# A change to a kernel

A Trainium2 kernel in Tile. Each change is traced through the code before it is run; then its result is given, and at the end why.

## The inputs

From the reference program:

~~~python
D_MODEL = 1024
BATCH = 1
SEQ = 512
DEPTH = 4
N_MIXERS = 4
N_CONV_LAYERS = (DEPTH + 3) // 4
N_HGRN_LAYERS = (DEPTH + 2) // 4
N_MLSTM_LAYERS = (DEPTH + 1) // 4
N_SB_LAYERS = DEPTH // 4
D_FF = 2816
FFN_CONV = 3
CONV_WIDTH = 31
HGRN_EXPAND = 128
HGRN_HEADS = D_MODEL // HGRN_EXPAND
HGRN_FDIM = HGRN_HEADS * HGRN_EXPAND
HGRN_VDIM = D_MODEL // HGRN_HEADS
HGRN_CHUNK = 32
MLSTM_INNER = 2 * D_MODEL
MLSTM_HEADS = 4
MLSTM_HDIM = MLSTM_INNER // MLSTM_HEADS
MLSTM_CONV = 4
MLSTM_QKV_BLOCK = 4
MLSTM_CHUNK = 64
SB_HEADS = 16
SB_HDIM = D_MODEL // SB_HEADS
SB_BLOCK = 128
DN_ALPHA = (2.0 * DEPTH) ** 0.25
DN_BETA = (8.0 * DEPTH) ** -0.25
LN_EPS = 1e-5
RMS_EPS = 1e-6
kernel_name = 'hybrid_interleaved_conditioned_trunk'
~~~

The reference program's inputs, by name, type and shape:

~~~text
x: float32 [1, 512, 1024]
c: float32 [1, 1024]
ada_w: float32 [4, 1024, 6144]
ada_b: float32 [4, 6144]
post_ln_g: float32 [4, 2, 1024]
post_ln_b: float32 [4, 2, 1024]
ffn_w_up: float32 [4, 1024, 5632]
ffn_conv_w: float32 [4, 3, 5632]
ffn_conv_b: float32 [4, 5632]
ffn_w_down: float32 [4, 2816, 1024]
cc_w_pw1: float32 [1, 1024, 2048]
cc_b_pw1: float32 [1, 2048]
cc_dw_w: float32 [1, 31, 1024]
cc_dw_b: float32 [1, 1024]
cc_ln_g: float32 [1, 1024]
cc_ln_b: float32 [1, 1024]
cc_w_pw2: float32 [1, 1024, 1024]
cc_b_pw2: float32 [1, 1024]
hg_lb_logits: float32 [4, 1024]
hg_w_in: float32 [1, 1024, 4096]
hg_norm_g: float32 [1, 128]
hg_w_out: float32 [1, 1024, 1024]
ml_w_up: float32 [1, 1024, 4096]
ml_conv_w: float32 [1, 4, 2048]
ml_conv_b: float32 [1, 2048]
ml_w_q: float32 [1, 512, 4, 4]
ml_w_k: float32 [1, 512, 4, 4]
ml_w_v: float32 [1, 512, 4, 4]
ml_w_gates: float32 [1, 6144, 8]
ml_b_gates: float32 [1, 8]
ml_norm_g: float32 [1, 2048]
ml_skip: float32 [1, 2048]
ml_w_down: float32 [1, 2048, 1024]
sb_w_qkv: float32 [1, 1024, 3072]
sb_w_out: float32 [1, 1024, 1024]
~~~

## The kernel

This version passes the check below. Parts that the changes do not touch are left out, as marked.

~~~python
import math
from contextlib import ExitStack, contextmanager
import numpy as np
import concourse.bass as bass
import concourse.tile as tile
from concourse import mybir
from concourse._compat import with_exitstack
F32 = mybir.dt.float32
F32R = mybir.dt.float32r
AF = mybir.ActivationFunctionType
ALU = mybir.AluOpType
PSUM = bass.MemoryType.PSUM
P = 128
D = 1024
T = 512
KD = D // P
NT = T // P
DEPTH = 4
D_FF = 2816
NF = D_FF // P
ALPHA = (2.0 * DEPTH) ** 0.25
LN_EPS = 1e-5
RMS_EPS = 1e-6
I32 = mybir.dt.int32
CONV_W = 31
CONV_G = 7
CONV_PE = 4 * CONV_G
# ... lines 28 to 37 stand in the diff
CB = 4
FB = 4
WBUFS = 3
TAIL = 3
HEAD = 3
C_CONVW, C_CONVB, C_ADAB, C_PG, C_PB, C_MIX = 0, 132, 176, 224, 240, 256
def pack_up(w):
    k, n = w.shape
    return w.reshape(k // P, P, n // P, P).transpose(2, 1, 0, 3).reshape(n // P, P, (k // P) * P)
def pack_down(w):
    k, n = w.shape
    a = w.reshape(k // (2 * P), 2, P, n // T, T)
    return a.transpose(3, 0, 2, 1, 4).reshape((n // T) * (k // (2 * P)), P, 2 * T)
def cols(v):
    return v.reshape(-1, P).T
def pack(inp):
    a = {k: np.asarray(v) for k, v in inp.items()}
    o = {}
    o["x"] = a["x"].reshape(T, D)
    o["c"] = a["c"].reshape(1, D)
    o["ident"] = np.eye(P, dtype=np.float32)
    for i in range(DEPTH):
        o[f"ada{i}"] = a["ada_w"][i].T.reshape(48, P, D)
        mix = []
        if i == 0:
            o["cpar"] = np.concatenate([cols(a["cc_b_pw1"][0]), cols(a["cc_dw_w"][0].reshape(-1)), cols(a["cc_dw_b"][0]),
                                        cols(a["cc_ln_g"][0]), cols(a["cc_ln_b"][0])], axis=1)
        elif i == 1:
            mix = [cols(a["hg_lb_logits"].reshape(-1))]
        elif i == 2:
            mix = [cols(a["ml_conv_w"][0].reshape(-1)), cols(a["ml_conv_b"][0]), cols(a["ml_norm_g"][0]),
                   cols(a["ml_skip"][0])]
        par = np.concatenate(
            [cols(a["ffn_conv_w"][i].reshape(-1)), cols(a["ffn_conv_b"][i]), cols(a["ada_b"][i]),
             cols(a["post_ln_g"][i].reshape(-1)), cols(a["post_ln_b"][i].reshape(-1))] + mix, axis=1)
        o[f"par{i}"] = par
        o[f"png{i}"] = a["post_ln_g"][i]
        o[f"pnb{i}"] = a["post_ln_b"][i]
        o[f"fup{i}"] = pack_up(a["ffn_w_up"][i])
        o[f"fdn{i}"] = pack_down(a["ffn_w_down"][i])
    o["pw1"] = pack_up(a["cc_w_pw1"][0])
    o["pw2"] = pack_down(a["cc_w_pw2"][0])
    o["bpw2"] = a["cc_b_pw2"]
    dw = np.zeros((CONV_PE, D), np.float32)
    dw[:] = a["cc_dw_w"][0][CONV_W - CONV_PE:]
    o["dwpe"] = dw.reshape(CONV_G, 4, KD, 4, 32).transpose(1, 4, 2, 0, 3).reshape(P, KD * CONV_G * 4)
    o["m4"] = np.tile(np.eye(32, dtype=np.float32), (4, 1))
    w = a["hg_w_in"][0]
    o["hqf"] = pack_up(w[:, :2 * D])
    o["hv"] = pack_down(w[:, 2 * D:3 * D])
    o["hg"] = pack_up(w[:, 3 * D:])
# ... lines 89 to 110 left out
    o["sqk"] = pack_up(w[:, :2 * D])
    o["sv"] = pack_down(w[:, 2 * D:])
# ... lines 113 to 117 left out
class Trunk:
    def __init__(self, ctx, tc, ins, out):
        self.ctx, self.tc, self.nc, self.ins, self.out = ctx, tc, tc.nc, ins, out
        nc = self.nc
        E = ctx.enter_context
        self.const = E(tc.tile_pool(name="const", bufs=1))
        self.wp = E(tc.tile_pool(name="wp", bufs=2))
        self.xp = E(tc.tile_pool(name="xp", bufs=1))
        self.sp = E(tc.tile_pool(name="sp", bufs=2))
        self.ps = E(tc.tile_pool(name="ps", bufs=1, space=PSUM))
# ... lines 128 to 136 left out
        self.sbc = self.const.tile([P, D], F32, name="sbc")
        cb = self.wp.tile([P, D], F32, tag="raw", bufs=3, name="cb")
        nc.sync.dma_start(out=cb, in_=ins["c"].broadcast_to([P, D]))
        nc.scalar.activation(out=self.sbc, in_=cb, func=AF.Silu)
        self.X = [self.xp.tile([P, D], F32, name=f"X{t}") for t in range(NT)]
        self.par = {}
# ... lines 143 to 149 left out
        self.late = 0
# ... lines 151 to 155 left out
    def begin_layer(self, i):
        nc = self.nc
        w = self.ins[f"par{i}"].shape[1]
        par = self.sp.tile([P, 368], F32, tag="par", name=f"par{i}")
        nc.sync.dma_start(out=par[:, :w], in_=self.ins[f"par{i}"])
        self.par[i] = par
        ab = self.sp.tile([P, 48], F32, tag="adab", name=f"adab{i}")
        nc.vector.tensor_copy(ab, par[:, C_ADAB:C_ADAB + 48])
        nc.vector.tensor_scalar(out=ab[:, 8:24], in0=ab[:, 8:24], scalar1=1.0, scalar2=None, op0=ALU.add)
        nc.vector.tensor_scalar(out=ab[:, 32:48], in0=ab[:, 32:48], scalar1=1.0, scalar2=None, op0=ALU.add)
# ... lines 166 to 171 left out
        for j in js:
            self.ada_q.append((i, j, ab, ac))
    def ada_unit(self, pool, bufs):
        nc = self.nc
        i, j, ab, ac = self.ada_q.pop(0)
        raw = pool.tile([P, D], F32, tag="araw", bufs=bufs, name=f"ada{i}_{j}")
        nc.sync.dma_start(out=raw, in_=self.ins[f"ada{i}"][j])
        nc.vector.tensor_tensor_reduce(out=raw, in0=raw, in1=self.sbc, scale=1.0, scalar=ab[:, j:j + 1],
                                       op0=ALU.mult, op1=ALU.add, accum_out=ac[:, j:j + 1])
    def fill(self, n=1):
        for _ in range(n):
            if self.apool is not None and self.ada_q:
# ... lines 184 to 186 left out
    def behind(self):
        with ExitStack() as es:
            for z in self.chain or ():
                es.enter_context(self.tc.issue_after(z.ins))
# ... lines 191 to 195 left out
    def unit(self, w, u, name, gate=None, rowc=None, pool=None, bufs=WBUFS, prio=WPRIO, into=None):
        nc = self.nc
        pool = pool or self.wp
        with self.tc.high_priority(offset=prio):
            raw = self.wp.tile([P, D], F32, tag="raw", bufs=3, name=f"r_{name}_{u}")
            nc.sync.dma_start(out=raw, in_=w[u])
            if gate is not None:
                r = raw.rearrange("p (a c) -> p a c", a=2)
                gr = gate.rearrange("p (a c) -> p a c", a=1).broadcast_to([P, 2, T])
                if rowc is None:
                    nc.vector.tensor_tensor(out=r, in0=r, in1=gr, op=ALU.mult)
                else:
                    nc.vector.scalar_tensor_tensor(out=r, in0=r, scalar=rowc, in1=gr, op0=ALU.mult, op1=ALU.mult)
            return self.parts(raw, f"{name}_{u}", pool, bufs, into)
    def parts(self, raw, name, pool=None, bufs=WBUFS, into=None):
        nc = self.nc
        pool = pool or self.wp
        tile_ = into or (lambda tag, nm: pool.tile([P, D], F32R, tag=tag, bufs=bufs, name=nm))
        hi = tile_("whi", f"wh_{name}")
# ... lines 215 to 218 left out
    def bank(self, name, tag="mm"):
        b = self.turn[tag].pop(0)
        self.turn[tag].append(b)
        return self.ps.tile([P, T], F32, tag=f"bank{b}", name=name)
    @contextmanager
    def together(self, *ready):
        traced = self.nc.cur_bb.bb.instructions
        n = len(traced)
        with self.tc.manual_schedule(engines={mybir.EngineType.PE}), self.tc.high_priority(offset=GPRIO):
# ... lines 228 to 234 left out
    def up_mm(self, ps, hl, c0, c1, ks=range(KD)):
# ... lines 236 to 241 left out
    def up_head(self, w, us, name):
        hl = {}
        for u in us:
            hl[u] = self.unit(w, u, name)
            self.pre[u] = self.bank(f"p_{name}_{u}")
# ... lines 247 to 249 left out
        self.late = 3
    def up(self, w, u, name, fills=1):
        if u in self.pre:
            ps = self.pre.pop(u)
        else:
            if self.late:
                self.late -= 1
# ... lines 257 to 260 left out
            ps = self.bank(f"p_{name}_{u}")
# ... lines 262 to 264 left out
    def ring(self, pool, src, name, keep=False, slots=None):
        nc = self.nc
        memo = {}
        def act(k, h):
            key = k if keep else (k, h)
            if key not in memo:
                with self.tc.high_priority(offset=WPRIO):
                    if slots:
                        ah, al = slots(k)
                    else:
                        ah = pool.tile([P, T], F32R, tag="ah", bufs=8, name=f"{name}h{k}_{h}")
                        al = pool.tile([P, T], F32R, tag="al", bufs=8, name=f"{name}l{k}_{h}")
# ... lines 277 to 281 left out
    def down(self, w, nk, act, name, halves, evict, head=0, tail=0, gate=None, rowc=None, early=0, turn=None, spare=None):
        npair = nk // 2
        def load(h, kp, into=None):
            return self.unit(w, h * npair + kp, name, None if gate is None else gate[:, h * T:(h + 1) * T], rowc, into=into)
# ... lines 286 to 293 left out
        if early:
            hls = [load(0, kp) for kp in range(early)]
            for t0 in (0, 2):
                banks = [self.bank(f"pe_{name}_{t0 + t}") for t in range(2)]
# ... lines 298 to 303 left out
        for h in range(halves):
            banks = [self.bank(f"p_{name}_{h}_{t}") for t in range(NT)]
# ... lines 306 to 318 left out
            hls = [load(h, kp, spare if kp > npair - nt else None) for kp in range(npair - nt, npair)]
# ... lines 320 to 323 left out
    def down_late(self, w, nk, act, name, evict, early, bridge, gate=None, rowc=None, spare=None):
# ... lines 325 to 327 left out
        def load(h, kp, into=None):
            return self.unit(w, h * npair + kp, name, None if gate is None else gate[:, h * T:(h + 1) * T], rowc, into=into)
# ... lines 330 to 337 left out
        for h, kps in early:
            hls = [load(h, kp) for kp in kps]
            for t0 in (0, 2):
                banks = [self.bank(f"pe_{name}_{h}_{t0 + t}") for t in range(2)]
# ... lines 342 to 355 left out
        hls = [[load(h, kp, spare if (h, kp) in last else None) for kp in left[h]] for h in range(2)]
# ... lines 357 to 362 left out
    def gate_rows(self, ep, i, which, tag="tr"):
        nc = self.nc
        gc = self.adac[i][:, (16 if which == 0 else 40):]
        gb = ep.tile([P, D], F32, name=f"gate{i}_{which}")
        if not (which == 1 and i):
            for q in range(2):
                dg = self.sp.tile([P, T], F32, tag="u", bufs=4, name=f"dg{i}_{which}_{q}")
# ... lines 370 to 372 left out
                ps = self.bank(f"gb{i}_{which}_{q}", tag)
# ... lines 374 to 376 left out
        name = f"dg{i}_{which}"
        raw = self.wp.tile([P, D], F32, tag="raw", bufs=3, name=f"r_{name}")
# ... lines 379 to 382 left out
        for q in range(2):
            ps = self.bank(f"gb{i}_{which}_{q}", tag)
# ... lines 385 to 388 left out
    def post_rows(self, i, which, tile):
        nc = self.nc
        rows = []
        for n in ("png", "pnb"):
            r = tile(f"{n}{i}_{which}")
            nc.sync.dma_start(out=r, in_=self.ins[f"{n}{i}"][which:which + 1, :].broadcast_to([P, D]))
            rows.append(r)
        return rows
    def settle(self):
        nc = self.nc
        if self.due is None:
            return
        g, b = self.post_rows(*self.due, lambda n: self.wp.tile([P, D], F32, tag="raw", bufs=3, name=n))
        self.due = None
        for t in range(NT):
            nc.vector.tensor_tensor(out=self.X[t], in0=self.X[t], in1=g, op=ALU.mult)
            nc.vector.tensor_tensor(out=self.X[t], in0=self.X[t], in1=b, op=ALU.add)
    def mod_cols(self, i, which, prev):
# ... lines 407 to 409 left out
        sc = ac[:, (8 if which == 0 else 32):][:, :KD]
        if prev is None:
            return sc, sh
# ... lines 413 to 415 left out
        GB = self.sp.tile([P, 2 * KD], F32, tag="GB", name=f"GB{i}_{which}")
        nc.vector.tensor_tensor(out=GB[:, :KD], in0=g, in1=sc, op=ALU.mult)
        nc.vector.tensor_tensor(out=GB[:, KD:], in0=b, in1=sc, op=ALU.mult)
        nc.vector.tensor_tensor(out=GB[:, KD:], in0=GB[:, KD:], in1=sh, op=ALU.add)
        return GB[:, :KD], GB[:, KD:]
    def new_h(self, name):
        self.hh = self.xp.tile([P, KD, T], F32R, tag="hh", name=f"hh_{name}")
        self.hl = self.xp.tile([P, KD, T], F32R, tag="hl", name=f"hl_{name}")
    def make_h(self, n, t, G, B, name):
        nc = self.nc
        ts_ = slice(t * P, (t + 1) * P)
        for q in range(2):
            ps = self.trbank(f"tr_{name}_{t}_{q}")
# ... lines 429 to 431 left out
            hf = self.sp.tile([P, 4, P], F32, tag="u", bufs=4, name=f"hf_{name}_{t}_{q}")
            for j in range(4):
# ... lines 434 to 437 left out
                else:
                    nc.vector.tensor_scalar(out=hf[:, j, :], in0=ps[:, j * P:(j + 1) * P], scalar1=G[:, k:k + 1],
                                            scalar2=B[:, k:k + 1], op0=ALU.mult, op1=ALU.add)
# ... lines 441 to 444 left out
    def first_h(self, i, w=None, us=(), name=None):
        nc, tc = self.nc, self.tc
        G, B = self.mod_cols(i, 0, None)
        self.new_h("first")
        with tc.tile_pool(name="start", bufs=1, side="right", reuse_waits="tile") as st:
            hl = []
            for u in us:
                self.pre[u] = self.bank(f"p_{name}_{u}")
            for k in range(KD):
# ... lines 454 to 464 left out
                if k < len(us):
                    hl.append(self.unit(w, us[k], name, pool=st, bufs=len(us), prio=0))
                    self.up_mm(self.pre[us[k]], hl[k], 0, T, range(k + 1))
    def sub_end(self, ep, i, which, nxt, bias=None, gate=None, due=True):
        nc = self.nc
        name = f"{i}{which}"
        assert self.due is None or not due
        if gate is None:
            gate = self.gate_rows(ep, i, which)
        if nxt is None:
            pg, pb = self.post_rows(i, which, lambda n: ep.tile([P, D], F32, name=n))
# ... lines 476 to 478 left out
        if bias is not None:
            nc.vector.tensor_tensor(out=bias, in0=bias, in1=gate, op=ALU.mult)
            for t in range(NT):
                nc.vector.scalar_tensor_tensor(out=self.X[t], in0=self.X[t], scalar=ALPHA, in1=bias, op0=ALU.mult, op1=ALU.add)
            alpha = 1.0
        if nxt is not None:
            G, B = self.mod_cols(nxt[0], nxt[1], (i, which))
        st = {}
        begun = set()
        def evict(h, t, ps, partial=False):
            hs = slice(h * T, (h + 1) * T)
            a = 1.0 if (h, t) in begun else alpha
            if partial:
                begun.add((h, t))
                nc.vector.scalar_tensor_tensor(out=self.X[t][:, hs], in0=self.X[t][:, hs], scalar=a, in1=ps,
                                               op0=ALU.mult, op1=ALU.add)
                return
            if h == 0:
                st[t] = self.sp.tile([P, 2, 6], F32, tag="st", bufs=4, name=f"st_{name}_{t}")
            X = self.X[t]
            nc.vector.scalar_tensor_tensor(out=X[:, hs], in0=X[:, hs], scalar=a, in1=ps, op0=ALU.mult, op1=ALU.add)
# ... lines 500 to 503 left out
            if nxt is None:
                for q in range(2):
# ... lines 506 to 508 left out
                    nc.vector.scalar_tensor_tensor(out=X[:, hs], in0=X[:, hs], scalar=mv[:, 2:3], in1=pb[:, hs],
                                                   op0=ALU.mult, op1=ALU.add)
# ... lines 511 to 516 left out
        return gate, evict
    def rstd(self, st, name):
# ... lines 519 to 521 left out
        nc.vector.tensor_scalar(out=mv[:, 1:2], in0=mv[:, 1:2], scalar1=LN_EPS, scalar2=None, op0=ALU.add)
# ... lines 523 to 526 left out
    def normalise(self, o, x, mv, split=True):
        nc = self.nc
        for q in range(2):
            hs = slice(q * T, (q + 1) * T)
            if q == 0 and split:
                nc.vector.tensor_scalar(out=o[:, hs], in0=x[:, hs], scalar1=mv[:, 2:3], scalar2=mv[:, 3:4],
                                        op0=ALU.mult, op1=ALU.add)
            else:
                nc.scalar.activation(out=o[:, hs], in_=x[:, hs], func=AF.Identity, scale=mv[:, 2:3], bias=mv[:, 3:4])
    def conformer(self, nxt):
# ... lines 537 to 545 left out
        with tc.tile_pool(name="cf", bufs=1, reuse_waits="tile") as op, ExitStack() as es, \
                tc.tile_pool(name="cd", bufs=1, space=bass.MemoryType.DRAM) as dr:
            par = op.tile([P, 288], F32, name="cpar")
            nc.sync.dma_start(out=par, in_=ins["cpar"])
            tm = op.tile([P, NT, D], F32, name="tm")
            st = [op.tile([P, KD, 6], F32, name=f"cst{t}") for t in range(NT)]
            cf = es.enter_context(tc.tile_pool(name="cg", bufs=1, reuse_waits="tile"))
# ... lines 553 to 566 left out
            for j in range(KD):
# ... lines 568 to 573 left out
                nc.vector.scalar_tensor_tensor(out=u[:, pad:pad + T], in0=pa, scalar=bp1(j), in1=sg, op0=ALU.add, op1=ALU.mult)
# ... lines 575 to 591 left out
                nc.vector.tensor_scalar(out=o, in0=u[:, :T], scalar1=dww(0, j), scalar2=dwb(j), op0=ALU.mult, op1=ALU.add)
                for tap in range(1, nd):
                    nc.vector.scalar_tensor_tensor(out=o, in0=u[:, tap:tap + T], scalar=dww(tap, j), in1=o,
                                                   op0=ALU.mult, op1=ALU.add)
                nc.vector.tensor_tensor(out=o, in0=pc, in1=o, op=ALU.add)
# ... lines 597 to 599 left out
            es.close()
            cf = es.enter_context(tc.tile_pool(name="ch", bufs=1, reuse_waits="tile"))
# ... lines 602 to 606 left out
            for j in range(KD):
# ... lines 608 to 610 left out
                v = cf.tile([P, T], F32, tag="us", bufs=3, name=f"cs{j}")
                nc.scalar.activation(out=v, in_=ps, func=AF.Silu, scale=lng(j), bias=lnb(j))
                us.append(v)
            bias = cf.tile([P, D], F32, name="bpw2")
            nc.sync.dma_start(out=bias, in_=ins["bpw2"].broadcast_to([P, D]))
            gate, evict = self.sub_end(cf, i, 0, nxt, bias)
            act = self.ring(cf, us, "cu", keep=True)
            self.down(ins["pw2"], KD, act, "pw2", 2, evict, tail=TAIL, gate=gate,
                      spare=lambda tag, nm: cf.tile([P, D], F32R, tag="tw", bufs=4, name=nm))
    def hgrn(self, nxt):
        nc, tc, ins = self.nc, self.tc, self.ins
        i = 1
        H = KD
        par = self.par[i]
        with tc.tile_pool(name="hg", bufs=1, reuse_waits="tile") as op, ExitStack() as es:
            og = [op.tile([P, T], F32, name=f"og{k}") for k in range(H)]
            ng = op.tile([P, 1], F32, name="hng")
            nc.sync.dma_start(out=ng, in_=ins["hng"])
            vs = es.enter_context(ExitStack())
            vp = vs.enter_context(tc.tile_pool(name="hv", bufs=1, side="right", reuse_waits="tile"))
            hp = es.enter_context(tc.tile_pool(name="hh", bufs=1, reuse_waits="tile"))
            rst = hp.tile([P, T], F32, name="rst")
            nc.sync.dma_start(out=rst, in_=ins["rst"])
            msk = vp.tile([P, P], I32, name="hmask")
            nc.sync.dma_start(out=msk, in_=ins["hmask"])
            S0 = vp.tile([P, P], F32, name="S0")
            nc.vector.memset(S0, 0.0)
            lg = [par[:, C_MIX + l * H:C_MIX + (l + 1) * H] for l in range(DEPTH)]
            lb = hp.tile([P, 8, H], F32, name="lb")
            mx, sm = lb[:, 4, :], lb[:, 5, :]
            nc.vector.tensor_tensor(out=mx, in0=lg[0], in1=lg[1], op=ALU.max)
            for l in range(2, DEPTH):
                nc.vector.tensor_tensor(out=mx, in0=mx, in1=lg[l], op=ALU.max)
            for l in range(DEPTH):
                nc.vector.tensor_tensor(out=lb[:, l, :], in0=lg[l], in1=mx, op=ALU.subtract)
            nc.scalar.activation(out=lb[:, 0:DEPTH, :], in_=lb[:, 0:DEPTH, :], func=AF.Exp)
            nc.vector.tensor_tensor(out=sm, in0=lb[:, 0, :], in1=lb[:, 1, :], op=ALU.add)
            for l in range(2, DEPTH):
                nc.vector.tensor_tensor(out=sm, in0=sm, in1=lb[:, l, :], op=ALU.add)
            nc.vector.reciprocal(out=sm, in_=sm)
            for l in range(i + 1):
                nc.vector.tensor_tensor(out=lb[:, l, :], in0=lb[:, l, :], in1=sm, op=ALU.mult)
            cum = lb[:, 6, :]
            nc.vector.tensor_copy(cum, lb[:, 0, :])
            for l in range(1, i + 1):
                nc.vector.tensor_tensor(out=cum, in0=cum, in1=lb[:, l, :], op=ALU.add)
            nc.vector.tensor_tensor(out=cum, in0=cum, in1=lb[:, 0, :], op=ALU.subtract)
            oml = lb[:, 7, :]
            nc.vector.tensor_scalar(out=oml, in0=cum, scalar1=-1.0, scalar2=1.0, op0=ALU.mult, op1=ALU.add)
            v = [[vp.tile([P, T], F32, tag="va", bufs=8, name=f"hv{t}_{h}") for h in range(2)] for t in range(NT)]
            def put_v(h, t, ps):
# ... lines 662 to 667 stand in the diff
            NC = T // HC
            c3 = lambda ap: ap.rearrange("p (n c) -> p n c", c=HC)
            at = lambda ap, x: c3(ap)[:, :, x:x + 1]
            bc = lambda ap: ap.broadcast_to([P, NC, HC])
            pj, SG, run = {}, {}, {}
            def project_q(hd):
                pq = self.up(ins["hqf"], hd, "hqf", fills=0)
                E, Q = wt("E", hd, 1), wt("Q", hd, QB)
                nc.scalar.activation(out=E, in_=pq, func=AF.Sigmoid)
                nc.vector.tensor_tensor(out=Q, in0=pq, in1=E, op=ALU.mult)
                pj[hd] = Q,
            def project_f(hd):
                pf = self.up(ins["hqf"], H + hd, "hqf", fills=0)
                F, K, G = wt("F", hd, QB), wt("K", hd, QB), wt("G", hd, QB)
                nc.scalar.activation(out=F, in_=pf, func=AF.Sigmoid)
                nc.scalar.activation(out=F, in_=F, func=AF.Identity, scale=oml[:, hd:hd + 1], bias=cum[:, hd:hd + 1])
                nc.scalar.activation(out=K, in_=F, func=AF.Copy, scale=-1.0, bias=1.0)
                nc.vector.tensor_scalar(out=G, in0=F, scalar1=2.0 ** 60, scalar2=1.0, op0=ALU.mult, op1=ALU.min)
                nc.vector.tensor_scalar(out=F, in0=F, scalar1=2.0 ** -60, scalar2=None, op0=ALU.max)
                pj[hd] += F, K, G
            def open_gate(hd):
                pg = self.up(ins["hg"], hd, "hg", fills=0)
                SG[hd] = vp.tile([P, T], F32, tag="SG", bufs=3, name=f"SG{hd}")
                act = nc.scalar.activation(out=SG[hd], in_=pg, func=AF.Sigmoid)
                nc.vector.tensor_tensor(out=SG[hd], in0=pg, in1=SG[hd], op=ALU.mult)
                return act
            def decay(hd, Q, F, K, G):
                nc.scalar.activation(out=F, in_=F, func=AF.Ln)
                nc.scalar.activation(out=G, in_=G, func=AF.Ln)
                nc.vector.tensor_tensor(out=F, in0=F, in1=G, op=ALU.add)
                B = wt("B", hd, 1)
                nc.vector.tensor_tensor_scan(out=B, data0=rst, data1=F, initial=0.0, op0=ALU.mult, op1=ALU.add)
                ex = hp.tile([P, 3, NC], F32, tag="ex", bufs=2, name=f"ex{hd}")
                fl = lambda z: ex[:, z, :].rearrange("p (n c) -> p n c", c=1)
                bl, br = at(B, HC - 1), at(B, HC // 2 - 1)
                nc.vector.tensor_tensor(out=fl(2), in0=bl, in1=br, op=ALU.subtract)
                nc.vector.tensor_copy(fl(0), br)
                nc.vector.tensor_copy(fl(1), bl)
                nc.scalar.activation(out=ex, in_=ex, func=AF.Exp)
                QP, KP, QD, KD_ = wt("QP", hd), wt("KP", hd), wt("QD", hd), wt("KD", hd)
                nc.vector.tensor_tensor(out=c3(G), in0=c3(B), in1=bc(br), op=ALU.subtract)
                nc.scalar.activation(out=B, in_=G, func=AF.Exp)
                nc.vector.tensor_tensor(out=QP, in0=Q, in1=B, op=ALU.mult)
                nc.scalar.activation(out=F, in_=G, func=AF.Exp, scale=-1.0)
                nc.vector.tensor_tensor(out=KP, in0=K, in1=F, op=ALU.mult)
                nc.vector.tensor_tensor(out=c3(KD_), in0=c3(KP), in1=bc(fl(2)), op=ALU.mult)
                nc.vector.tensor_tensor(out=c3(QD), in0=c3(QP), in1=bc(fl(0)), op=ALU.mult)
                return QP, KP, QD, KD_, ex[:, 1, :]
            def mix(hd, stag, QP, KP, QD, KD_, dec):
                pk = self.bank(f"hkz{hd}", "sc")
                for b in range(NT):
                    nc.tensor.transpose(pk[:, b * P:(b + 1) * P], KD_[:, b * P:(b + 1) * P], self.ident)
                kt = wt("kt", hd, 1)
                nc.scalar.copy(kt, pk)
                yield
                pS = self.bank(f"hS{hd}", stag)
                for b in range(NT):
                    bs = slice(b * P, (b + 1) * P)
                    nc.tensor.matmul(pS[:, bs], KP[:, bs], QP[:, bs], start=True, stop=True)
                sT = wt("sT", hd)
                nc.vector.tensor_tensor(
                    out=sT.bitcast(I32).rearrange("p (b t) -> p b t", b=NT),
                    in0=pS.bitcast(I32).rearrange("p (b t) -> p b t", b=NT),
                    in1=msk.rearrange("p (b t) -> p b t", b=1).broadcast_to([P, NT, P]), op=ALU.bitwise_and)
                vh = [v[b][hd // 4][:, (hd % 4) * P:(hd % 4 + 1) * P] for b in range(NT)]
                yield
                pv = [self.bank(f"hkv{hd}_{r}", "kv") for r in range(4)]
                for b in range(NT):
                    bs = slice(b * P, (b + 1) * P)
                    for r in range(4):
                        if 4 * b + r < NC - 1:
                            rs = slice(32 * r, 32 * r + 32)
# ... lines 740 to 750 stand in the diff
                    bs = slice(b * P, (b + 1) * P)
                    nc.tensor.matmul(po[:, bs], sT[:, bs], vh[b], start=(b == 0), stop=False)
                yield
                for n in range(NC):
                    b, r = divmod(n, 4)
                    nc.tensor.matmul(po[32 * r:32 * r + 32, b * P:(b + 1) * P], QD[:, n * HC:(n + 1) * HC], Ss[n],
                                     start=False, stop=(b == NT - 1), tile_position=(0, 32 * r))
                sq = wt("sT", f"sq{hd}")
                nc.scalar.activation(out=sq, in_=po, func=AF.Square)
                ms = hp.tile([P, 8], F32, tag="ms", bufs=2, name=f"ms{hd}")
                nc.vector.tensor_reduce(out=ms[:, 0:4], in_=sq.rearrange("p (b d) -> p b d", b=NT),
                                        axis=mybir.AxisListType.X, op=ALU.add)
                nc.vector.tensor_scalar(out=ms[:, 0:4], in0=ms[:, 0:4], scalar1=1.0 / P, scalar2=RMS_EPS,
                                        op0=ALU.mult, op1=ALU.add)
                nc.gpsimd.tensor_tensor(out=ms[:, 4:8], in0=ms[:, 0:4], in1=self.mhalf[:, 0:4], op=ALU.pow)
                ob = wt("ob", hd, 1)
                for b in range(NT):
                    nc.scalar.mul(ob[:, b * P:(b + 1) * P], po[:, b * P:(b + 1) * P], ms[:, 4 + b:5 + b])
                yield
                pt = self.bank(f"hot{hd}", "sc")
                for b in range(NT):
                    nc.tensor.transpose(pt[:, b * P:(b + 1) * P], ob[:, b * P:(b + 1) * P], self.ident)
                nc.vector.tensor_tensor(out=og[hd], in0=pt, in1=SG[hd], op=ALU.mult)
                yield
            def decays(pr, act):
                if act is not None:
# ... lines 777 to 790 stand in the diff
                a, b = 2 * pr, 2 * pr + 1
                end = pr == H // 2 - 1
                us = [(project_q, a), (project_f, a), (open_gate, a), (project_q, b), (project_f, b), (open_gate, b)]
                if end:
                    us = us[:2] + us[3:5] + [us[2], us[5]]
                for z, (fn, hd) in enumerate(us):
                    todo.append((6 * pr + z, lambda fn=fn, hd=hd: last.update(x=fn(hd))))
                d = 6 * pr + (4 if end else 6)
                todo.append((d - 0.1, lambda pr=pr, end=end: decays(pr, None if end else last["x"])))
                for hd, ts_ in ((a, HA_END if end else HA), (b, HB_END if end else HB)):
                    for z, t in enumerate(ts_):
                        todo.append((d + t + 0.001 * z, lambda hd=hd: next(run[hd])))
            for z in range(6):
                todo.append((6 * H // 2 + z / 2, lambda: next(dn)))
            todo.sort(key=lambda x: x[0])
            with tc.manual_schedule(engines={mybir.EngineType.PE}):
                for _, fn in todo:
# ... lines 808 to 813 stand in the diff
    def mlstm(self, nxt):
        nc, tc, ins = self.nc, self.tc, self.ins
        i = 2
        H, DH, NM = 4, 512, 16
        par = self.par[i]
        cw = lambda tap, m: par[:, C_MIX + tap * NM + m:C_MIX + tap * NM + m + 1]
        cb, ngc, skc = ((lambda m, o=o: par[:, C_MIX + o + m:C_MIX + o + m + 1]) for o in (64, 80, 96))
        offs = [0, 512, 896, 1152]
        with tc.tile_pool(name="mx", bufs=1, reuse_waits="tile") as mp, \
                tc.tile_pool(name="md", bufs=1, space=bass.MemoryType.DRAM) as dr:
            xc = [mp.tile([P, T], F32, name=f"xc{m}") for m in range(NM)]
            with tc.tile_pool(name="ma", bufs=1, reuse_waits="tile") as ap:
                vd = [dr.tile([2, P, D], F32, name=f"mvd{h}") for h in range(H)]
                Sr = [ap.tile([P, 1280], F32, name=f"Sr{h}") for h in range(H)]
                self.psum(mm="012", at="34", sm="5", tr="67")
                self.up_head(ins["mup"], [0, 1, 2], "mup")
                self.turn["mm"] = [0, 1]
                tri = ap.tile([P, P], F32, name="tri")
                nc.sync.dma_start(out=tri, in_=ins["tri"])
                nc.vector.tensor_scalar(out=tri, in0=tri, scalar1=DH ** -0.5, scalar2=None, op0=ALU.mult)
                bd4 = ap.tile([P, P], F32, name="bd4")
                nc.sync.dma_start(out=bd4, in_=ins["bd4"])
                wc = ap.tile([P, NM, 4, 4], F32, name="wc")
                nc.sync.dma_start(out=wc, in_=ins["mqkv"].rearrange("p (m k o) -> p m k o", m=NM, k=4))
                msel = ap.tile([P, 8], F32, name="msel")
                nc.sync.dma_start(out=msel, in_=ins["msel"])
                bg = ap.tile([4, 2], F32, name="mbg")
                nc.sync.dma_start(out=bg, in_=ins["mbg"])
                pG = self.bank("mgates", "sm")
                cnt = [0] * 4
                def gate_mm(q, w, x):
                    nc.tensor.matmul(pG[32 * q:32 * q + 32, :], w, x, start=(cnt[q] == 0), stop=(cnt[q] == 7),
                                     tile_position=(0, 32 * q))
                    cnt[q] += 1
                def scores(hd, ys):
                    for sb in range(NT):
                        n = T - sb * P
                        ps = self.bank(f"ms{hd}_{sb}", "at")
                        for q in range(4):
                            c = q % 2 * T
                            xh, xl, yh, yl = ys[q // 2]
                            for k, (a, b) in enumerate(((yh, xh), (yh, xl), (yl, xh))):
                                nc.tensor.matmul(ps[:, :n], a[:, c + sb * P:c + (sb + 1) * P], b[:, c + sb * P:c + T],
                                                 start=(q == 0 and k == 0), stop=(q == 3 and k == 2))
                        d = Sr[hd][:, offs[sb]:offs[sb] + n]
                        nc.vector.tensor_tensor(out=d[:, :P], in0=ps[:, :P], in1=tri, op=ALU.mult)
                        if n > P:
                            nc.scalar.mul(d[:, P:], ps[:, P:n], DH ** -0.5)
                gate = self.gate_rows(mp, i, 0)
                for hd in range(H):
                    wg = ap.tile([P, 4, 3, 32], F32, tag="wg", bufs=1, name=f"wg{hd}")
# ... lines 865 to 867 left out
                    for q in range(4):
# ... lines 869 to 873 left out
                        if m == 3:
                            self.turn["at"].append(2)
                        nc.scalar.activation(out=o, in_=px, func=AF.Identity, scale=cw(3, m), bias=cb(m))
                        for s in (1, 2, 3):
                            nc.vector.scalar_tensor_tensor(out=o[:, s:], in0=px[:, :T - s], scalar=cw(3 - s, m),
                                                           in1=o[:, s:], op0=ALU.mult, op1=ALU.add)
# ... lines 880 to 896 left out
                        if q % 2 == 0:
                            ys.append([ap.tile([P, w], F32R, tag=n, bufs=2, name=f"{n}{m}")
                                       for n, w in (("whi", D), ("wlo", D), ("ph", 1280), ("pl", 1280))])
                        xh, xl, yh, yl = (z[:, q % 2 * T:(q % 2 + 1) * T] for z in ys[-1])
                        wh, wl = (z[:, D + q % 2 * P:D + (q % 2 + 1) * P] for z in ys[-1][2:])
# ... lines 902 to 913 left out
                        vs = ap.tile([P, T], F32, tag="y", bufs=4, name=f"mvs{m}")
                        nc.scalar.copy(vs, ps)
                        for u in range(2):
                            nc.sync.dma_start(out=vd[hd][u].rearrange("p (b c) -> p b c", b=2)[:, :, q * P:(q + 1) * P],
                                              in_=vs[:, 2 * u * P:2 * (u + 1) * P].rearrange("p (b c) -> p b c", b=2))
# ... lines 919 to 926 left out
                    if hd == 1:
                        self.settle()
                gs = self.sp.tile([P, T], F32, tag="u", bufs=4, name="gs")
                nc.scalar.copy(gs, pG)
                u4 = lambda nm: self.sp.tile([P, T], F32, tag="u", bufs=4, name=nm)[0:4, :]
                gi, gf, ga = u4("gi"), u4("gf"), u4("ga")
                gb = ap.tile([P, 32 + 4 * P], F32, tag="bd", bufs=1, name="gb")[0:4, 0:T]
                for z, dst in ((0, gi), (1, gf)):
                    ps = self.trbank(f"mg{z}")
                    nc.tensor.matmul(ps[0:4, :], msel[:, 4 * z:4 * z + 4], gs, start=True, stop=True)
                    nc.vector.tensor_scalar(out=dst, in0=ps[0:4, :], scalar1=bg[:, z:z + 1], scalar2=None, op0=ALU.add)
# ... lines 938 to 942 left out
                nc.vector.tensor_tensor_scan(out=ga, data0=on4, data1=gf, initial=0.0, op0=ALU.mult, op1=ALU.add)
                nc.vector.tensor_tensor(out=gi, in0=gi, in1=ga, op=ALU.subtract)
                nc.vector.tensor_tensor_scan(out=gb, data0=on4, data1=gi, initial=0.0, op0=ALU.mult, op1=ALU.max)
                nc.vector.tensor_tensor(out=ga, in0=ga, in1=gb, op=ALU.add)
# ... lines 947 to 955 left out
                self.turn["at"].append(5)
                scores(H - 1, ys)
                for hd in range(H):
# ... lines 959 to 961 left out
                    for sb in range(NT):
                        n = T - sb * P
                        e = self.sp.tile([P, T], F32, tag="u", bufs=4, name=f"me{hd}_{sb}")
                        nc.vector.tensor_scalar(out=e[:, :n], in0=pM[:, sb * P:], scalar1=cols_[:, 0, sb, hd:hd + 1],
                                                scalar2=0.0, op0=ALU.add, op1=ALU.min)
# ... lines 967 to 973 left out
                    for sb in range(NT):
                        for z in (ph, pl):
                            nc.tensor.matmul(pd[:, sb * P:], self.onesr, z[:, offs[sb]:offs[sb] + T - sb * P],
                                             start=(sb == 0 and z is ph), stop=(sb == NT - 1 and z is pl))
                    rc = ap.tile([P, 4, NT], F32, tag="rc", bufs=2, name=f"rc{hd}")
                    ju = self.sp.tile([P, T], F32, tag="u", bufs=4, name=f"ju{hd}")[:, 0:P]
                    for t in range(NT):
                        nc.vector.tensor_tensor_reduce(out=ju, in0=pd[:, t * P:(t + 1) * P], in1=self.ident, scale=1.0, scalar=0.0,
                                                       op0=ALU.mult, op1=ALU.add, accum_out=rc[:, 2, t:t + 1])
# ... lines 983 to 986 left out
                    hn = [ap.tile([P, DH], F32, tag="y", bufs=4, name=f"hn{hd}_{t}") for t in range(NT)]
                    for t in range(NT):
                        pn = self.bank(f"mn{hd}_{t}", "at")
# ... lines 990 to 994 left out
                        st = self.sp.tile([P, 2, 6], F32, tag="st", bufs=4, name=f"mst{hd}_{t}")
                        mv = self.sp.tile([P, 4], F32, tag="mv", bufs=4, name=f"mmv{hd}_{t}")
# ... lines 997 to 1000 left out
                        nc.vector.tensor_scalar(out=mv[:, 1:2], in0=mv[:, 1:2], scalar1=LN_EPS, scalar2=None, op0=ALU.add)
# ... lines 1002 to 1006 left out
                    for q in range(4):
# ... lines 1008 to 1012 left out
                        nc.vector.scalar_tensor_tensor(out=xc[m], in0=pt, scalar=ngc(m), in1=xc[m], op0=ALU.mult, op1=ALU.add)
# ... lines 1014 to 1018 left out
            with tc.tile_pool(name="mb", bufs=1, reuse_waits="tile") as bp:
                self.psum(mm="012345", tr="67")
                gate, evict = self.sub_end(bp, i, 0, nxt, gate=gate)
                self.down(ins["mdn"], NM, self.ring(bp, xc, "mu"), "mdn", 2, evict, tail=TAIL, gate=gate,
                          spare=lambda tag, nm: bp.tile([P, D], F32R, tag="tw", bufs=4, name=nm))
    def stick(self, nxt):
# ... lines 1025 to 1027 left out
        with tc.tile_pool(name="so", bufs=1, reuse_waits="tile") as op, ExitStack() as es:
            so = []
            kp = es.enter_context(tc.tile_pool(name="sk", bufs=1, reuse_waits="tile"))
            v = [kp.tile([P, D], F32, name=f"sv{t}") for t in range(NT)]
# ... lines 1032 to 1035 left out
            self.settle()
# ... lines 1037 to 1041 left out
            gate = self.gate_rows(op, i, 0, "mm")
# ... lines 1043 to 1055 left out
            def scores(p, g):
# ... lines 1057 to 1061 left out
                zb = [self.bank(f"z{g}_{p}{hh}", "z") for hh in range(2)]
# ... lines 1063 to 1071 left out
                for hh in range(2):
                    for name, sc in (("g", -1.0), ("b", 1.0)):
                        nc.scalar.activation(out=st[name, p, part][hh][:, c0:c0 + n], in_=zb[hh][:, 0:n], func=AF.Sigmoid,
                                             scale=sc * HD ** -0.5)
                if g == 1:
                    return
                for hh in range(2):
                    G, B = st["g", p, part][hh], st["b", p, part][hh]
# ... lines 1080 to 1090 left out
            def turn_a(p, part):
                a = st["a", p, part] = [kp.tile([P, T], F32, tag=f"a{part}", bufs=AB[part], name=f"sa{part}{p}{hh}") for hh in range(2)]
                for hh in range(2):
                    ps = self.bank(f"at{part}_{p}{hh}", "t")
# ... lines 1095 to 1105 left out
            def values(p, bs):
# ... lines 1107 to 1121 left out
                if 1 in bs:
                    so.append([op.tile([P, T], F32R, name=f"so{z}{p}") for z in "hl"])
                    nc.scalar.copy(so[p][0], po)
                    nc.vector.tensor_tensor(out=so[p][1], in0=po, in1=so[p][0].bitcast(F32), op=ALU.subtract)
            gate, done = self.sub_end(op, i, 0, nxt, gate=gate, due=False)
            late = {}
            dn = self.down_late(ins["swo"], KD, lambda k, h: so[k], "swo", done, [(1, (0, 1)), (0, (0, 1))], (2,), gate=gate,
                                spare=lambda tag, nm: late["p"].tile([P, D], F32R, tag="tw", bufs=4, name=nm))
            todo = []
            for p in range(KD):
                for z, u in (("q", p), ("k", KD + p)):
                    for half in range(2):
                        todo.append((2 * p + (z == "k") + half / 2, lambda u=u, d=(z, p), half=half: project(u, d, half)))
                for at, fn in ((2.4, lambda p=p: scores(p, 0)), (2.9, lambda p=p: scores(p, 1)), (3.4, lambda p=p: scores(p, 2)),
                               (4.4, lambda p=p: turn_a(p, 0)), (4.9, lambda p=p: values(p, (3,))), (5.4, lambda p=p: turn_a(p, 1)),
                               (5.9, lambda p=p: turn_c(p)), (6.4, lambda p=p: values(p, (2, 0, 1)))):
                    if p < KD - 1 or at < 6:
                        todo.append((2 * p + at, fn))
            for z in range(8):
                todo.append((2 * KD + z / 2, lambda: next(dn)))
            todo.sort(key=lambda x: x[0])
            with tc.manual_schedule(engines={mybir.EngineType.PE}):
                for _, fn in todo:
# ... lines 1145 to 1147 left out
            es.close()
            late["p"] = es.enter_context(tc.tile_pool(name="sf", bufs=1, reuse_waits="tile"))
            self.psum(mm="234501", tr="67")
            for _ in dn:
                pass
    def ffn(self, i, nxt):
        nc, tc = self.nc, self.tc
        par = self.par[i]
        up_w, dn_w = self.ins[f"fup{i}"], self.ins[f"fdn{i}"]
        with tc.tile_pool(name=f"g{i}", bufs=1, reuse_waits="tile") as gp:
            gs = [gp.tile([P, T], F32, name=f"g{i}_{j}") for j in range(NF)]
            self.apool, self.abufs = gp, FB
            self.flush(i, 40)
            def conv(ps, m, nm):
                o = self.sp.tile([P, T], F32, tag="u", bufs=4, name=f"{nm}{i}_{m}")
                w = [par[:, C_CONVW + tap * 44 + m:C_CONVW + tap * 44 + m + 1] for tap in range(3)]
                nc.scalar.activation(out=o, in_=ps, func=AF.Identity, scale=w[2], bias=par[:, C_CONVB + m:C_CONVB + m + 1])
                for s in (1, 2):
                    nc.vector.scalar_tensor_tensor(out=o[:, s:], in0=ps[:, :T - s], scalar=w[2 - s], in1=o[:, s:],
                                                   op0=ALU.mult, op1=ALU.add)
                return o
            self.up_head(up_w, [0, NF, 1], f"f{i}")
            for j in range(NF):
                pg = self.up(up_w, j, f"f{i}")
                cg = conv(pg, j, "cg")
                pv = self.up(up_w, NF + j, f"f{i}", fills=2 if j < 4 else 1)
                cv = conv(pv, NF + j, "cv")
                nc.scalar.activation(out=cg, in_=cg, func=AF.Silu)
                nc.vector.tensor_tensor(out=gs[j], in0=cg, in1=cv, op=ALU.mult)
                if j == 10:
                    self.settle()
                if j == NF - 4:
                    gate = self.gate_rows(gp, i, 1)
            self.flush(99, 0)
            self.apool = None
            gate, evict = self.sub_end(gp, i, 1, nxt, gate=gate)
            self.down(dn_w, NF, self.ring(gp, gs, f"gr{i}"), f"d{i}", 2, evict, tail=TAIL, gate=gate,
                      spare=lambda tag, nm: gp.tile([P, D], F32R, tag="araw", bufs=FB, name=nm))
@with_exitstack
def trunk_kernel(ctx, tc, ins, out, layers=range(DEPTH), parts=("mix", "ffn")):
    k = Trunk(ctx, tc, ins, out)
    todo = [(i, w) for i in layers for w in (0, 1) if ("mix", "ffn")[w] in parts]
    started = set()
    for n, (i, w) in enumerate(todo):
        nxt = todo[n + 1] if n + 1 < len(todo) else None
        for l in ([i] if w == 0 and n > 0 else (i, i + 1) if w == 1 else (i,)):
            if l not in started and l in list(layers):
                started.add(l)
                k.begin_layer(l)
        if n == 0:
# ... lines 1198 to 1201 left out
            else:
                with tc.tile_pool(name="start", bufs=1, reuse_waits="tile") as st:
                    k.flush(i, 48, st, 8)
                G, B = k.mod_cols(i, w, None)
# ... lines 1206 to 1212 left out
def launch(inputs, **kw):
# ... lines 1214 to 1219 left out
    out = nc.dram_tensor("out_0_dram", (T, D), F32, kind="ExternalOutput").ap()
# ... lines 1221 to 1223 left out
    return r.results[0]["out_0_dram"].reshape(1, T, D)
def kernel(**inputs):
    return launch(inputs)
~~~

## The check

Each version is built for the chip and then run in the instruction-level simulator with its race detector on. The run must end, and the outputs must be finite and agree with the reference within bounds. A version can fail by a data race, a semaphore race, a deadlock, NaN or inf, wrong values, a read of memory that it has not written, or a refusal by the build. The simulator fills memory that was never written with NaN and refuses most reads of bytes that still belong to an earlier tile. Tile gives a tile its slot at its first write; tiles of one tag take their slots in the order in which the code first writes them, while other ready work may be reordered; a deadlock over slots is found when the kernel is built. The race detector takes semaphore waits and drains, with what follows from them, as order. Queue order serves between TensorE's matmuls and transposes, except in the row-tile case below; on another engine it does not order a compute instruction's write after an earlier compute instruction's read, whatever the distance. It also counts as data races, when nothing orders them, two engines on one PSUM bank and 32-partition quadrant, reads included; two matmuls from different row tiles of one tiling mode into one bank and quadrant; and two Pool instructions in which different Q7 cores both read or both write the same 16 partitions, the cores being counted from each operand's start partition. A wait on an engine's compute instruction covers its earlier compute instructions. Most reads of SBUF or PSUM bytes last written under another tensor's name are refused, padding included.

## Change 1, to the kernel above

~~~diff
--- before.py
+++ after.py
@@ -28,10 +28,11 @@
 HC = 32
 WPRIO = 150
 GPRIO = 40
-HA = (1.5, 1.5, 2.5, 2.5, 3.5, 4.5)
-HB = (2.52, 3.52, 3.53, 4.9, 4.9, 5.9)
-HA_END = (1.5, 1.5, 2.5, 2.5, 3.5, 4.5)
-HB_END = (2.52, 3.52, 3.53, 4.9, 4.9)
+HA = (1.6, 1.7, 2.3, 2.6, 4.3, 5.8)
+HB = (2.4, 3.1, 4.32, 5.4, 6.3, 8.0)
+HA_END = (1.5, 1.5, 2.2, 2.7, 3.7, 4.7)
+HB_END = (2.22, 2.8, 3.72, 4.8, 4.9)
+SPRIO = 200
 SB = 15
 QB = 3
 BB, AB = (2, 3), (2, 2)
@@ -662,6 +663,7 @@
                 nc.scalar.copy(v[t][h], ps)
             hid = lambda k, h: (self.hh[:, k, :], self.hl[:, k, :])
             self.down(ins["hv"], KD, hid, "hv", 2, put_v, head=HEAD)
+            self.settle()
             self.psum(mm="01", sc="2", kv="3456", sm="7")
             def wt(tag, hd, bufs=2):
                 return hp.tile([P, T], F32, tag=tag, bufs=bufs, name=f"{tag}{hd}")
@@ -740,11 +742,12 @@
                             nc.tensor.matmul(pv[r][:, bs], kt[rs, bs], vh[b][rs, :], start=True, stop=True,
                                              tile_position=(32 * r, 0))
                 Ss = [S0]
-                for n in range(NC - 1):
-                    Sn = hp.tile([P, P], F32, tag="S", bufs=SB, name=f"S{hd}_{n}")
-                    nc.vector.scalar_tensor_tensor(out=Sn, in0=Ss[n], scalar=dec[:, n:n + 1],
-                                                   in1=pv[n % 4][:, n // 4 * P:(n // 4 + 1) * P], op0=ALU.mult, op1=ALU.add)
-                    Ss.append(Sn)
+                with tc.high_priority(offset=SPRIO):
+                    for n in range(NC - 1):
+                        Sn = hp.tile([P, P], F32, tag="S", bufs=SB, name=f"S{hd}_{n}")
+                        nc.vector.scalar_tensor_tensor(out=Sn, in0=Ss[n], scalar=dec[:, n:n + 1],
+                                                       in1=pv[n % 4][:, n // 4 * P:(n // 4 + 1) * P], op0=ALU.mult, op1=ALU.add)
+                        Ss.append(Sn)
                 yield
                 po = self.bank(f"ho{hd}", "sm")
                 for b in range(NT):
@@ -777,14 +780,16 @@
                     with tc.issue_after(act.ins):
                         nc.scalar.preload_act_table_set("natural_log_exp_and_others")
                 for hd in (2 * pr, 2 * pr + 1):
-                    run[hd] = mix(hd, "sc" if hd % 2 else "sm", *decay(hd, *pj.pop(hd)))
-                if pr == 1:
-                    self.settle()
+                    with tc.high_priority(offset=SPRIO + 100 if act is None else 0):
+                        dec = decay(hd, *pj.pop(hd))
+                    run[hd] = mix(hd, "sc" if hd % 2 else "sm", *dec)
             gate, evict = self.sub_end(op, i, 0, nxt, gate=self.gate_rows(op, i, 0, "mm"), due=False)
             free = [(tag, QB) for _ in range(QB) for tag in "QFKG"] + [("QP", 2), ("QP", 2), ("KP", 2), ("KP", 2)]
             slot = lambda k: [hp.tile([P, T], F32R, tag=tag, bufs=n, name=f"hos{k}{tag}") for tag, n in free[2 * k:2 * k + 2]]
+            late = {}
             dn = self.down_late(ins["hwo"], KD, self.ring(None, og, "ho", keep=True, slots=slot), "hwo", evict,
-                                [(1, (0, 1, 2))], (0, 1, 2), gate=gate, rowc=ng)
+                                [(1, (0, 1)), (0, (0,))], (1, 2), gate=gate, rowc=ng,
+                                spare=lambda tag, nm: late["p"].tile([P, D], F32R, tag="tw", bufs=4, name=nm))
             todo = []
             last = {}
             for pr in range(H // 2):
@@ -808,6 +813,8 @@
                     fn()
             self.due = i, 0
             next(run[H - 1])
+            vs.close()
+            late["p"] = es.enter_context(tc.tile_pool(name="hw", bufs=1, side="right", reuse_waits="tile"))
             self.psum(mm="345601", tr="27")
             for _ in dn:
                 pass
~~~

### Trace

**Step 1. The hunks in order.**
- Constants: `HA`, `HB`, `HA_END`, `HB_END` get new times, and `SPRIO = 200` is new. These times place the steps of `mix` in `todo`, which sets the TensorE order and so the order of PSUM bank use.
- `self.settle()` moves to just after the `hv` down. It touches `X`, the `raw` tag (3 slots) and `self.due`.
- The `S` chain of `mix` goes under `high_priority`. Tag `S` keeps 15 slots of [128,128].
- `decays`: `decay` goes under `high_priority`, with offset 300 when `act is None`. The old `settle` is removed.
- `down_late`: early becomes `[(1, (0, 1)), (0, (0,))]`, the bridge `(1, 2)`, and a `spare` with tag `tw` is added from `late["p"]`.
- End: `vs.close()`, then pool `hw` opens on the right side, before `self.psum(mm="345601", tr="27")`.

**Step 2. Count of generator steps.** `mix` yields six times: after `kt`, after `sT`, after `Ss`, after the first `po` matmuls, after `ob`, after `og`. `HA`, `HB` and `HA_END` have six times, and `HB_END` has five. `next(run[H - 1])` after the loop supplies the sixth for head 7, so the counts agree.

**Step 3. The moved settle.** Does anything write `X` between the old and the new place? The projections and `put_v` write `v` and `wt` tiles, while `X` is next written by `evict`, driven by `dn`. The assertion `self.due is None or not due` gets `due=False`. The move keeps settle ahead of every `evict`, so the values are unaffected.

**Step 4. The S chain and its slots.** NC = 512/32 = 16, so each head writes 15 `S` tiles and fills all 15 slots. In a regular pair, head a reads `Ss` at d+4.304 and head b writes its own at d+4.322. Head b reads at d+6.304, and the next a writes at d+8.302. These are ordered. Across the last pair (pr=2 has d=18, pr=3 has d=6·3+4=22), head 6 writes its `S` at 22+2.202=24.202, while head 5 reads at 18+6.304=24.304. Here the VectorE writes wait for TensorE. The matmuls of head 6's third step write only `kv` banks, which head 5's chain (22.322) frees, and 24.304 precedes head 6's fourth step at 24.703. No cycle arises from `S`.

**Step 5. Tags of `decay`.** `QP`, `KP`, `QD` and `KD` have 2 slots each. `decays(pr+1)` in a regular pair comes at d+5.9, before head b reads `QD` at d+6.304, so `QD` of the next b waits for that read. It is the last write of `decay`, and the TensorE read does not depend on it. For the last pair, `decays` comes at 21.9, and `ex` of head 7 waits for head 5's chain traced at 22.322. That chain needs `pv` of head 5 and the `S` slots freed by head 4's fifth step (22.304), neither of which uses head 7's tiles. Other ready work can run ahead of a tile waiting for a slot, so this also closes.

**Step 6. SG, 3 slots.** `open_gate(7)` at 18+5=23.0 needs the slot of `SG[4]`, freed by head 4's sixth step at 18+5.805=23.805. Its TensorE work fills only an `mm` bank, and the next `mm` user is `dn` at 24.0. By itself this is satisfiable, provided TensorE reaches 23.805.

**Step 7. One-slot tags `kt` and `ob`.** Regular pair: `kt` of a is read at d+2.302 and b's is written at d+2.4. `ob` of a is read at d+5.805 and b's written at d+6.304. At the boundary, head 5 reads `kt` at 22.322 and head 6 writes it at 23.5. These are ordered.

**Step 8. Bank 7.** `self.psum(mm="01", sc="2", kv="3456", sm="7")` gives `sm` one bank, and `bank` asks for tag `bank7` from a pool with `bufs=1`. Two tiles use it: `pS = self.bank(f"hS{hd}", stag)` for even heads (`"sc" if hd % 2 else "sm"`), and `po = self.bank(f"ho{hd}", "sm")` for all heads. `po` lives from the fourth step through the fifth, where the `QD` matmuls accumulate and ACT reads it.
- First pair, d=6: `hS0` 7.701, `ho0` 8.603 to 10.304, `ho1` 11.403 to 12.304.
- Second pair, d=12: `hS2` at 13.701, after 12.304. Good.
- Third pair, d=18: `hS4` 19.701, `ho4` 20.603 to 22.304, `ho5` 23.403 to 24.304.
- Last pair, d=22: `hS6` at 22+1.501=23.501.

Is 23.501 inside `ho5`'s life? Yes: 23.403 < 23.501 < 24.304. The old table put both steps of head 5 at 18+4.9, that is 22.903 and 22.904, ahead of 23.501, so the overlap is new.

**Step 9. Does another line save it?** `todo.sort(key=lambda x: x[0])` fixes the order, and the loop runs under `tc.manual_schedule(engines={mybir.EngineType.PE})`, which holds TensorE to code order. TensorE then has: 23.403 first `po` matmuls of head 5 into bank 7; 23.5 transposes for head 6 into bank 2; 23.501 the `KP`·`QP` matmuls of head 6 into a new tile of bank 7; later, 24.304 the `QD` matmuls into `ho5`. The tile at 23.501 needs `ho5` released. That release follows all accessors of `ho5`, including the matmuls of 24.304 and the ACT `Square` and `mul` after them. Those matmuls stand behind 23.501 on the same engine. `turn["sm"]` has no second entry in the printed lines of `hgrn`, and the priority offset does not alter the TensorE order. The cycle is closed.

**Step 10. Remaining places.** Bank 2: `hkz6` at 23.5 follows `hS5` (21.101), read by VectorE; `hot4` at 23.805 needs `hkz6` copied by ACT into `kt`. No cycle. `slot` still has 12+4=16 entries for eight k. `late["p"]` is assigned before the drain of `dn`; whether an earlier `next(dn)` calls `spare` lies in left-out lines. `vs.close()` follows the trace of head 7's last step, the last reader of `SG`.

**Step 11. Weighing.** The only failure found is the slot cycle on bank 7 between `ho5` and `hS6`. It depends on fixed numbers and a fixed TensorE order, so it should hold on every schedule and be met while building. The remaining doubt is whether the manual schedule really holds TensorE to code order. The forecast is a deadlock.

Verdict before the run: it deadlocks (chance of passing: 8 in 100).

### Result

The version deadlocked.

~~~text
DeadlockException: Deadlock detected!
Tile par3_13804 (needed by I-13805, InstDMACopy from kernel.py::161) is waiting for a slot of tag 'par' of pool 'sp' (bufs=2); all of that tag's slots are held by par1_1827, par2_7373.
Tile SG7_6666 (needed by I-6667, InstActivation from kernel.py::693) is waiting for a slot of tag 'SG' of pool 'hv' (bufs=3); all of that tag's slots are held by SG4_5905, SG5_6163, SG6_6556.
Tile wh_hwo_1_7052 (needed by I-7053, InstTensorCopy from kernel.py::216) is waiting for a slot of tag 'whi' of pool 'wp' (bufs=3); all of that tag's slots are held by wh_hwo_0_6954, wh_hwo_4_6697, wh_hwo_5_6704.
Tile hS6_6681 (needed by I-6682, InstMatmult from kernel.py::728) is waiting for a slot of tag 'bank7' of pool 'ps' (bufs=1); all of that tag's slots are held by ho5_6669.
Tile r_hwo_6_7126 (needed by I-7127, InstDMACopy from kernel.py::202) is waiting for a slot of tag 'raw' of pool 'wp' (bufs=3); all of that tag's slots are held by r_hwo_1_7049, r_hwo_2_7080, r_hwo_3_7119.
Tile QD7_6516 (needed by I-6524, InstTensorTensor from kernel.py::716) is waiting for a slot of tag 'QD' of pool 'hh' (bufs=2); all of that tag's slots are held by QD5_6211, QD6_6495.
If the tiles on a line above must be live at the same time, raise bufs= for their tag or give some of them another tag.
  line 1233, in kernel: return launch(inputs)
  line 1228, in launch: with tile.TileContext(nc) as tc:
~~~

## Trying a fix

Steps 8 and 9 found it: the message's `hS6` waits for `bank7`, held by `ho5`, because 23.501 lies between 23.403 and 24.304. A repair can put `hS6` outside that interval. Head 6's first two steps both move ahead of 23.403, leaving the other times as set.

~~~diff
--- before.py
+++ after.py
@@ -31,5 +31,5 @@
 HA = (1.6, 1.7, 2.3, 2.6, 4.3, 5.8)
 HB = (2.4, 3.1, 4.32, 5.4, 6.3, 8.0)
-HA_END = (1.5, 1.5, 2.2, 2.7, 3.7, 4.7)
+HA_END = (1.3, 1.3, 2.2, 2.7, 3.7, 4.7)
 HB_END = (2.22, 2.8, 3.72, 4.8, 4.9)
 SPRIO = 200
~~~

`hS6` now stands at 23.301, after `ho4` (22.304) and before `ho5` (23.403). `sT6` can take the slot that `sq4` leaves, so `ho5` gets bank 7. `kt5` is read at 22.322, before `kt6`. Later, `ob6` waits for `hot5` at 26.005, ahead of `ho7` at 26.803, so that closes too. The doubt left is the new `down_late` split and pool `hw`, which rest on left-out lines and space totals. Chance of passing: 86 in 100.

The patched version passed the check.

The run confirms that the two times in `HA_END` suffice in the check; the patched version was not run on a chip. The patch cures the fault: `hS6` is finished with before `ho5` needs the bank. It gives up only head 6's first two set times. The cause guesses at no left-out line. The times are not the only place to mend: `pS` of head 6 could take tag `"sc"` (bank 2) instead.

## Why change 1 failed

A tile waits for a slot until every access to the tile that holds it is over, and a one-slot tag leaves no other slot. The wait and the holder of the slot come from the message. The order comes from `todo.sort(key=lambda x: x[0])` under `manual_schedule` for the PE.

In the kernel that passed before, `HB` had 4.9 twice, so head 5's two steps on `ho5` fell at 22.903 and 22.904, ahead of `hS6` at 23.501. The new 5.4 and 6.3 took that protection away.

On a chip. The build stops while the instructions are being ordered, so no program exists and nothing reaches a chip.

The trace in hindsight. The forecast was right, and by the true cause. Steps 8 and 9 decided it.

Step 6's proviso, "provided TensorE reaches 23.805", is borne out: the message lists `SG7` waiting with `SG4` still held. The `QD` wait that step 5 gives for a regular pair is in the message too, as `QD7`. Step 11's doubt about whether the manual schedule holds TensorE to code order is settled in effect: `hS6` stopped while `ho5` was held. Step 10 left the `spare` calls to left-out lines; the patched version keeps `late["p"]` unchanged and passed. The trace named no second fault, and the run showed none.

To carry over. When step times in a manually ordered TensorE schedule move, list first write and last access of every tile in each tag against the tag's slots, one-slot PSUM tags first, within the pairs and across the boundaries between them, above all where the last pair has its own offset (22 here, not 24) and time table.
